# A change to a kernel

A Trainium2 kernel in raw Bass. Each change is traced through the code before it is run; then its result is given, and at the end why.

## The inputs

From the reference program:

~~~python
D_MODEL = 2048
BATCH = 1
SEQ = 256
DEPTH = 1
DEC_BATCH = 8
DEC_SEQ = 8
PAST_LEN = 1024
PAGE_SIZE = 128
HEAD_DIM = 64
ATT_HEADS = (D_MODEL // 2) // HEAD_DIM
ATT_GROUPS = ATT_HEADS // 4
ATT_HPG = ATT_HEADS // ATT_GROUPS
ATT_WIDTH = ATT_HEADS * HEAD_DIM
KV_WIDTH = ATT_GROUPS * HEAD_DIM
N_BRANCH = 3
CMP_BLOCK = 32
CMP_STRIDE = 16
CMP_RATIO = CMP_BLOCK // CMP_STRIDE
CMP_HIDDEN = 256
SEL_BLOCK = 64
N_SEL = 8
WINDOW = 512
Q_BLOCK = 128
HG_KEY = 128
HG_VAL = 128
HG_HEADS = (D_MODEL // 2) // HG_VAL
HG_WIDTH = HG_HEADS * HG_VAL
HG_CHUNK = 64
MIX_WIDTH = ATT_WIDTH + HG_WIDTH
D_FF = 256 * ((8 * D_MODEL // 3 + 255) // 256)
N_BUCKETS = 32
MAX_DISTANCE = 1024
EPS = 1e-6
IN_SPLITS = (ATT_WIDTH, 2 * N_BRANCH * KV_WIDTH, N_BRANCH * ATT_HEADS,
             HG_HEADS * HG_KEY, HG_HEADS * HG_KEY, HG_WIDTH, HG_WIDTH)
D_IN = sum(IN_SPLITS)
kernel_name = 'nsa_hgrn2_macaron_decode_step'
~~~

The reference program's inputs, by name, type and shape:

~~~text
x_prompt: float32 [1, 256, 2048]
x_sample: float32 [8, 8, 2048]
cache_cmp_kv: float32 [1, 80, 128, 2, 4, 64]
cache_slc_kv: float32 [1, 80, 128, 2, 4, 64]
state_win_kv: float32 [1, 8, 512, 2, 4, 64]
state_hgrn: float32 [1, 8, 8, 128, 128]
page_table: int32 [8, 8]
rel_bias_table: float32 [32, 16]
hgrn_lower_bound: float32 [2, 1024]
norm_ffn1: float32 [1, 2048]
w_ffn1_gate_up: float32 [1, 2048, 11264]
w_ffn1_down: float32 [1, 5632, 2048]
norm_mix: float32 [1, 2048]
w_in: float32 [1, 2048, 6704]
q_norm: float32 [1, 4, 4, 64]
k_norm: float32 [1, 3, 4, 64]
w_cmp1: float32 [1, 2, 2, 1024, 256]
b_cmp1: float32 [1, 2, 256]
w_cmp2: float32 [1, 2, 256, 64]
b_cmp2: float32 [1, 2, 64]
attn_out_norm: float32 [1, 1024]
hgrn_out_norm: float32 [1, 8, 128]
w_out: float32 [1, 2048, 2048]
norm_ffn2: float32 [1, 2048]
w_ffn2_gate_up: float32 [1, 2048, 11264]
w_ffn2_down: float32 [1, 5632, 2048]
~~~

## The kernel

This version passes the check below. Parts that the changes do not touch are left out, as marked.

~~~python
from contextlib import ExitStack
import numpy as np
import concourse.bass as bass
from concourse import mybir
F32 = mybir.dt.float32
F32R = mybir.dt.float32r
I32 = mybir.dt.int32
ALU = mybir.AluOpType
ACT = mybir.ActivationFunctionType
AX = mybir.AxisListType
P = 128
D = 2048
KT = D // P
TP, NB, TS = 256, 8, 8
T = TP + NB * TS
DFF = 5632
GROUPS = 2
# ... lines 18 to 20 left out
NPG = PAST // PAGE
HD, HEADS, G = 64, 16, 4
# ... lines 23 to 25 left out
HG = 8
# ... lines 27 to 31 left out
C_CP = C_CS + TS * 64
C_ALL = C_CP + TP * 16
NKS = 1616
# ... lines 35 to 40 stand in the diff
        self.make = make
    def __missing__(self, name):
        self[name] = self.make("s_" + name)
        return self[name]
class Chain:
    def __init__(self, eng, sem):
        self.eng, self.sem, self.base, self.k, self.mark = eng, sem, 0, 0, 0
    def __call__(self, ins):
        ins.then_inc(self.sem, 1)
        self.k += 1
        self.eng.wait_ge(self.sem, self.base + self.k)
# ... lines 52 to 57 left out
def build(nc, io, scr):
    ctx = ExitStack()
    with ctx:
        BASE = 16512
        KB = 1024
        def at(name, off, shape, dt=F32):
            n = 4
            for d in shape[1:]:
                n *= d
            assert off * KB + n <= 207.8 * KB, (name, off, n)
            return nc.alloc_sbuf_tensor_at(name, shape, dt, offset=BASE + -(-int(off * KB) // 32) * 32)
        s = Sems(lambda n: ctx.enter_context(nc.semaphore(n)))
        bank = [ctx.enter_context(nc.psum_tensor(f"bank{i}", [P, 512], F32)) for i in range(8)]
        ident = at("ident", 0, [P, P])
        ones = at("ones", 0.5, [P, P])
        pair_ones = at("pair_ones", 1, [P, P])
        same_gt = at("same_gt", 1.5, [P, P])
        gain1 = at("gain1", 2, [P, KT])
# ... lines 76 to 81 left out
        b1c = at("b1c", 2.3125, [P, 4])
        b2k = at("b2k", 2.34375, [P, 1])
        b2v = at("b2v", 2.375, [64, HD])
        eps_c = at("eps_c", 2.625, [P, 1])
# ... lines 86 to 89 left out
        table = at("table", 3.09375, [33, HEADS])
        ptab = at("ptab", 3.1875, [1, NB * NPG], I32)
# ... lines 92 to 94 left out
        kcs = at("kcs", 4.125, [P, 2, NB * 64])
        vcs = at("vcs", 8.125, [64, NB, G * HD])
        xt = at("xt", 16.125, [P, KT, T])
        xh = at("xh", 36.125, [P, KT, T], F32R)
        xl = at("xl", 56.125, [P, KT, T], F32R)
# ... lines 100 to 105 left out
        sq = at("sq", 195.2, [P, 4, T])
# ... lines 107 to 110 left out
        sqsum = at("sqsum", 202.95, [P, T])
        rt = at("rt", 204.25, [P, T])
        rs = at("rs", 206.5, [P, T])
# ... lines 114 to 120 left out
        xh2 = at("xh2", 140.125, [P, KT, T], F32R)
        xl2 = at("xl2", 160.125, [P, KT, T], F32R)
# ... lines 123 to 142 stand in the diff
        w1p = at("w1p", 90.125, [P, 2, 2, 8, 256])
        chp = at("chp", 122.125, [P, 8, 66])
# ... lines 145 to 187 left out
        am = at("am", 68.125, [P, HG, 64])
        ebl = at("ebl", 67.5, [P, HG, NB])
# ... lines 190 to 196 stand in the diff
        dn = lambda f, g: dict(kind="dn", f=f, g=g, n=2 * KT, body=8, size=HALF * P, m=P)
        phases = [ph(0, g) for g in range(GROUPS) for ph in (gu, dn)]
        phases += [dict(kind="in", t0=0, n=20, body=4, size=D, m=P, col=0),
# ... lines 200 to 204 left out
        for k, ph in enumerate(phases):
# ... lines 206 to 212 left out
        FFN1, MIX_IN, MIX_OUT, FFN2 = phases[:4], phases[4:7], phases[7:8], phases[8:]
        FFN1[-1]["norm"], MIX_OUT[0]["norm"] = 1, 2
        FIRST = dict(h=(hh, hl), sg=sg, ht=ht, tg=tg, tu=tu, rs=rs)
        SECOND = dict(h=(hh2, hl2), sg=sg2, ht=ht2, tg=tg2, tu=tu2, rs=rs2)
# ... lines 217 to 223 stand in the diff
            iters = ph["n"] // ph["body"]
            if ph["norm"]:
                for i in range(iters):
                    do(i, i == iters - 1)
                return
            if iters > 1:
                with eng.Fori(0, iters - 1) as i:
                    do(i, False)
            do(iters - 1, True)
# ... lines 233 to 245 left out
        def load_weights(sp, ph):
            def do(i, last):
                for j in range(ph["body"]):
                    a = ph["n0"] + j
                    sp.wait_ge(s["lo_ready"], a + 1 + ph["body"] * i)
                    dst = wraw[:, a % RAW, 0:ph["size"]].rearrange("p (k m) -> p k m", m=ph["m"])
                    sp.dma_start(dst, w_src(ph, i, j)).then_inc(s[f"raw{a % RAW}"], 16)
            steps(sp, ph, do)
        def split_hi(act, ph, a, i, size):
            act.wait_ge(s[f"raw{a % RAW}"], 16 * (a // RAW + 1) + 16 * (ph["body"] // RAW) * i)
            act.wait_ge(s["tile_done"], a + 1 + ph["body"] * i)
            act.activation(whi[:, a % 2, 0:size], wraw[:, a % RAW, 0:size], ACT.Copy).then_inc(s["hi_ready"], 1)
        def split_lo(dve, ph, a, i, size):
            dve.wait_ge(s["hi_ready"], a + 1 + ph["body"] * i)
            dve.tensor_tensor(wlo[:, a % 2, 0:size], wraw[:, a % RAW, 0:size], whi[:, a % 2, 0:size].bitcast(F32),
                              ALU.subtract).then_inc(s["lo_ready"], 1)
        def size_after(ph, j, last):
            return ph["next"] if last and j == ph["body"] - 1 else ph["size"]
        def act_phase(act, ph):
            def do(i, last):
                for j in range(ph["body"]):
                    a = ph["n0"] + j
                    if size := size_after(ph, j, last):
                        split_hi(act, ph, a + 1, i, size)
                    if ph["kind"] == "gu" and j % 2 == 0:
                        k = ph["pair0"] + j // 2
                        act.wait_ge(s["tg_ready"], k + 1 + 2 * i)
                        act.wait_ge(s["ev"], ph["ev0"] - 1 + j // 2 + 2 * i)
                        act.activation(ph["b"]["sg"][:, k % 2, :], ph["b"]["tg"][:, k % 2, :], ACT.Silu
                                       ).then_inc(s["sg_ready"], 1)
                    if ph["norm"] and (ph["kind"] == "out" or j % 2):
                        q = j if ph["kind"] == "out" else j // 2
# ... lines 278 to 284 stand in the diff
            def do(i, last):
                for j in range(ph["body"]):
# ... lines 287 to 334 left out
        def pe_phase(pe, ph):
            def do(i, last):
                for j in range(ph["body"]):
# ... lines 338 to 348 left out
                    for k in range(kts):
# ... lines 350 to 356 left out
                        mm = pe.matmul(b, wlo[:, a % 2, c], h[:, kk, :], start=False, stop=end)
                    mm.then_inc(s["tile_done"], 1)
            if ph["kind"] == "dn":
                pe.wait_ge(s["ev"], ph["ev0"])
            steps(pe, ph, do)
        def act_split_x(act, k, t):
            hi, lo = NORMS[k]["x"]
            act.activation(hi[:, t, :], xt[:, t, :], ACT.Copy, scale=NORMS[k]["gain"][:, t:t + 1]).then_inc(s["nxh"], 1)
        def dve_split_x(dve, k, t):
            hi, lo = NORMS[k]["x"]
            dve.wait_ge(s["nxh"], KT * k + t + 1)
# ... lines 368 to 410 stand in the diff
        TOK = [(0, P), (P, P), (2 * P, NB * TS)]
        def pe_compress_rows(pe, u, v, src, nch, ready, count):
# ... lines 413 to 427 stand in the diff
                    for j in range(8):
# ... lines 429 to 439 stand in the diff
            else:
                nb, cw = (2, 64) if nch == P else (1, 16)
                for g in range(G):
                    for b in range(nb):
                        o = (g * nb + b) * HD
                        for et in range(2):
                            c0 = g * nch + b * cw
# ... lines 447 to 478 stand in the diff
            for g2 in range(2):
                c = slice(g2 * nch, (g2 + 1) * nch)
                dve.scalar_tensor_tensor(out=dst(g2), in0=kq[0][:, c], scalar=gain_k[:, g2:g2 + 1], in1=kq[3][:, c],
                                         op0=ALU.mult, op1=ALU.mult).then_inc(s["c_kc"], 1)
        def dve_compress_values(dve, u, nch, i):
            dve.wait_ge(s["c_2"], u + 1)
            if nch == P:
                src = bank[7][0:64, :].rearrange("p (g b d) -> p b g d", g=4, b=2)
                for b in range(2):
                    dve.tensor_tensor(vcs[:, bass.ds(2 * i + b, 1), :].rearrange("p o (g d) -> p (o g) d", d=HD),
                                      src[:, b], b2v[:, :].unsqueeze(1).to_broadcast([64, 4, HD]),
                                      ALU.add).then_inc(s["c_vc"], 1)
            else:
# ... lines 492 to 507 stand in the diff
        def act_qk(act):
            act.activation(gsig[:, 0:TP], proj[0:48, T_GATE, 0:TP], ACT.Sigmoid).then_inc(s["g_sig"], 1)
# ... lines 510 to 512 left out
            for x in range(len(QK) + 1):
                if x < len(QK):
                    if x >= 2:
                        act.wait_ge(s["m_ss"], x - 1)
                    act.activation(msq[:, x % 2, :], proj[:, QK[x], :], ACT.Square).then_inc(s["m_sq"], 1)
                if x >= 1:
# ... lines 519 to 521 left out
                    act.activation(mrt[:, (x - 1) % 2, :], bank[(x - 1) % 2][:, 0:T], ACT.Sqrt, scale=1.0 / HD,
                                   bias=eps_c[:, 0:1]).then_inc(s["m_rt"], 1)
# ... lines 524 to 597 left out
        def mix_sync(sp):
# ... lines 599 to 622 left out
            for b in range(NB):
                sp.dma_start(io["o_win_sample"][0, b, 512 - TS:512].rearrange("t v g d -> t (v g d)"),
                             kvt[TS * b:TS * b + TS, 2, 1024:1536]).then_inc(s["kv_out"], 16)
            sp.wait_ge(s["g_sig"], 2)
            sp.dma_start(scr["gates"], gsig[:, TP:T]).then_inc(s["gs_out"], 16)
            sp.wait_ge(s["gs_out"], 16)
# ... lines 629 to 640 stand in the diff
                             ).then_inc(s["tb_ld"], 16)
            for h in range(HEADS):
                r = slice(TS * h, TS * h + TS)
                sp.dma_start(bbr[r, 0:1032], bias_ap(h * C_ALL + 120, [[1, TS], [1, 1032]])).then_inc(s["bb_ld"], 16)
                sp.dma_start(bbr[r, 1032:1552], bias_ap(h * C_ALL + C_WIN, [[1, TS], [1, 520]])).then_inc(s["bb_ld"], 16)
                sp.dma_start(bbr[r, 1552:1616], bias_ap(h * C_ALL + C_CS, [[64, TS], [1, 64]])).then_inc(s["bb_ld"], 16)
            sp.wait_ge(s["a_o"], 16)
            with sp.Fori(0, NB) as b:
                for k in range(NPG):
                    page = sp.value_load(ptab[0:1, bass.ds(NPG * b + k, 1)], min_val=0, max_val=cache_slc.shape[0] - 1)
# ... lines 651 to 655 left out
            sp.wait_ge(s["s_o"], 4 * NB + 1)
# ... lines 657 to 673 left out
        UNITS = [(i, g) for i in range(2) for g in range(G)]
# ... lines 675 to 884 left out
            def do(b, last):
                act.wait_ge(s["s_cm"], b + 1)
                exp(2, 1552, 1616).then_inc(s["s_ce"], 1)
                act.wait_ge(s["s_wm"], b + 1)
                exp(1, 1032, 1552).then_inc(s["s_e"], 1)
                if not last:
                    keys(b + 1)
                act.wait_ge(s["s_sm"], b + 1)
                exp(0, 0, 1032).then_inc(s["s_e"], 1)
                for r in (0, 2):
                    act.wait_ge(s["s_ptr"], 4 * b + r + 1)
                    act.activation(pts[:, r * 512:(r + 1) * 512], bank[r % 2][:, :], ACT.Copy).then_inc(s["s_eva"], 1)
# ... lines 897 to 993 left out
        CH, SUB = 64, 16
        NC = TP // CH
# ... lines 996 to 1353 left out
        def mix_dve(dve):
            link = Chain(dve, s["dve_chain"])
            dve.wait_ge(s["ev"], EV_IN)
# ... lines 1357 to 1364 left out
            dve.sem_inc(s["s_add"], 1)
            dve.sem_inc(s["s_o"], 1)
# ... lines 1367 to 1370 left out
        def mix_pool(pool):
            pool.wait_ge(s["ev"], EV_IN)
            pool.memset(q2[:, :, :, :, :].rearrange("p a b c t -> p (a b c t)"), 0.0).then_inc(s["q2_zero"], 1)
            pool.memset(chp[:, :, 64:66], 0.0).then_inc(s["chp_pad"], 1)
            pool_gates(pool)
# ... lines 1376 to 1432 stand in the diff
            for ph in MIX_OUT + FFN2:
                load_weights(sp, ph)
            mix_sync_end(sp)
# ... lines 1436 to 1441 stand in the diff
                (b2v[:, :], io["b_cmp2"][0, 1].unsqueeze(0).to_broadcast([64, HD])),
                (gain1[:, :], io["norm_ffn1"][0].rearrange("(k p) -> p k", p=P)),
# ... lines 1444 to 1447 left out
                (gain_att[:, :], io["attn_out_norm"][0].rearrange("(k p) -> p k", p=P)),
                (gain_hg[:, :], io["hgrn_out_norm"][0].rearrange("h d -> d h")),
# ... lines 1450 to 1491 stand in the diff
            for ph in MIX_IN:
                act_phase(act, ph)
            mix_act(act)
            split_hi(act, MIX_OUT[0], MIX_OUT[0]["n0"], 0, D)
            for ph in MIX_OUT:
                act_phase(act, ph)
# ... lines 1498 to 1546 stand in the diff
            dve_norm(dve, 1)
# ... lines 1548 to 1553 left out
            dve.wait_ge(s["ev"], FFN2[0]["ev0"])
# ... lines 1555 to 1606 stand in the diff
         ('o_hgrn_sample', (1, NB, HG, P, P))]
def _constants():
# ... lines 1609 to 1619 left out
    seen = np.concatenate([full >= 0, (win >= 0) & (win < 512),
                           np.tile(np.arange(64) < 63, TS), (cp >= 0) & np.tile(np.arange(16) < 15, TP)])
    onehot = np.zeros((33, C_ALL), np.float32)
    onehot[np.where(seen, bucket(dist), 32), np.arange(C_ALL)] = 1.0
# ... lines 1624 to 1630 left out
    cst, bst = 16 * np.arange(64)[:, None], 64 * np.arange(17)[None]
    ov = np.clip(np.minimum(cst + 32, bst + 64) - np.maximum(cst, bst), 0, None) / 32
# ... lines 1633 to 1644 stand in the diff
    for name, shape in _OUTS:
        io[name] = nc.dram_tensor(name, shape, F32, kind="ExternalOutput").ap()
    scr = {"bias": nc.dram_tensor("scratch_bias", (HEADS, C_ALL), F32, kind="Internal").ap(),
# ... lines 1648 to 1651 stand in the diff
~~~

## The check

Each version is built for the chip and then run in the instruction-level simulator with its race detector on. The run must end, and the outputs must be finite and agree with the reference within bounds. A version can fail by a data race, a semaphore race, a deadlock, NaN or inf, wrong values, a read of memory that it has not written, or a refusal by the build. The simulator fills memory that was never written with NaN and refuses most reads of bytes that still belong to an earlier tile.

## Change 1, to the kernel above

~~~diff
--- before.py
+++ after.py
@@ -35,6 +35,7 @@
 RAW = 4
 SLOTS = 5
 N_SMALL = 21
+NB_ROWS = -(-C_ALL // 512)
 class Sems(dict):
     def __init__(self, make):
         super().__init__()
@@ -123,20 +124,20 @@
         hl2 = at("hl2", 180.125, [P, FG, T], F32R)
         sq2 = at("sq2", 180.125, [P, 4, T])
         sqsum2 = at("sqsum2", 185.25, [P, T])
-        w1 = at("w1", 36.125, [P, 2, 2, 8, 256])
-        rows = at("rows", 68.125, [P, 2, 16, 256])
-        ch = [at(f"ch{v}", 100.125 + 16.25 * v, [P, 8, 520]) for v in range(2)]
-        rows_g = at("rows_g", 140.125, [P, 2, G, 16 * HD])
-        hc = at("hc", 132.75, [P, 2, 512])
-        w2 = at("w2", 136.75, [P, 2, 2, HD])
-        kraw = at("kraw", 189, [P, 256])
-        ksq = at("ksq", 190, [P, 256])
-        krt = at("krt", 191, [P, 256])
-        krs = at("krs", 201.2, [P, 256])
-        kq_s = [kraw, ksq, krt, krs]
-        xin = at("xin", 140.125, [P, 3, D])
+        brow = at("brow", 36.125, [HEADS, C_ALL])
+        w1raw = at("w1raw", 76.125, [P, 8, 2, 256])
+        pages = [at(f"pages{k}", 92.125 + 16 * k, [P, 16, G, 8, 8]) for k in range(2)]
+        sq0 = at("sq0", 124.125, [P, 4, T])
+        sqsum0 = at("sqsum0", 129.25, [P, T])
+        rt0 = at("rt0", 130.5, [P, T])
+        hc = at("hc", 132.125, [P, 2, 512])
+        kq_s = [at(f"kq_s{k}", 136.125 + k, [P, 256]) for k in range(4)]
+        w1h = at("w1h", 140.125, [P, 8, 2, 256], F32R)
+        w1l = at("w1l", 156.125, [P, 8, 2, 256], F32R)
+        chh = at("chh", 172.125, [P, 8, 520], F32R)
+        chl = at("chl", 188.375, [P, 8, 520], F32R)
+        w2 = at("w2", 204.75, [P, 2, 2, HD])
         onehot = at("onehot", 172.125, [33, C_ALL])
-        brow = at("brow", 197.125, [HEADS, 2, 512])
         q2 = at("q2", 36.125, [P, 2, 2, 4, T])
         kvt = at("kvt", 56.125, [P, 3, 12 * P])
         rows_p = at("rows_p", 74.125, [16, G, 16 * HD])
@@ -190,7 +191,6 @@
         ebc = at("ebc", 67.75, [P, 4, HG])
         vm_ = at("vm", 116.125, [64, 2, NB, P])
         s0 = at("s0", 36.125, [P, SLOTS, NB, P])
-        so = at("so", 76.125, [P, 3, D])
         block = ctx.enter_context(nc.Block())
         X = lambda a: a.rearrange("p a b -> p (a b)")
         gu = lambda f, g: dict(kind="gu", f=f, g=g, n=2 * FG, body=4, size=D, m=P)
@@ -217,7 +217,7 @@
         for ph in phases:
             ph["b"] = SECOND if ph.get("f") else FIRST
             ph["x"] = (xh2, xl2) if ph.get("f") else (xh, xl)
-        NORMS = [dict(x=(xh, xl), sq=sq, sum=sqsum, rt=rt, rs=rs, gain=gain1),
+        NORMS = [dict(x=(xh, xl), sq=sq0, sum=sqsum0, rt=rt0, rs=rs, gain=gain1),
                  dict(x=(xh, xl), sq=sq, sum=sqsum, rt=rt, rs=rs, gain=gain_mix),
                  dict(x=(xh2, xl2), sq=sq2, sum=sqsum2, rt=rt2, rs=rs2, gain=gain2)]
         def steps(eng, ph, do):
@@ -278,7 +278,7 @@
                         m = 4 * i + q
                         act.wait_ge(s["ev"], ph["ev0"] + m + 1)
                         act_split_x(act, ph["norm"], m)
-                        act.wait_ge(s["nsum"], KT * (ph["norm"] - 1) + m + 1)
+                        act.wait_ge(s["nsum"], KT * ph["norm"] + m + 1)
                         act.activation(NORMS[ph["norm"]]["sq"][:, q, :], xt[:, m, :], ACT.Square).then_inc(s["nsq"], 1)
             steps(act, ph, do)
         def dve_phase(dve, ph):
@@ -368,43 +368,25 @@
             dve.scalar_tensor_tensor(out=lo[:, t, :], in0=xt[:, t, :], scalar=NORMS[k]["gain"][:, t:t + 1],
                                      in1=hi[:, t, :].bitcast(F32), op0=ALU.mult, op1=ALU.subtract).then_inc(s["nxl"], 1)
         def act_norm(act, k):
-            if k == 0:
-                for t in range(KT):
-                    act_split_x(act, 0, t)
-                    if t >= 4:
-                        act.wait_ge(s["nss"], t - 3)
-                    act.activation(sq[:, t % 4, :], xt[:, t, :], ACT.Square).then_inc(s["nsq"], 1)
-            act.wait_ge(s["nss"], KT + k)
-            act.activation(NORMS[k]["rt"][:, :], bank[4][:, 0:T], ACT.Sqrt, scale=1.0 / D, bias=eps_c[:, 0:1]
+            act.wait_ge(s["nss"], k + 1)
+            act.activation(NORMS[k]["rt"][:, :], bank[6][:, 0:T], ACT.Sqrt, scale=1.0 / D, bias=eps_c[:, 0:1]
                            ).then_inc(s["nrt"], 1)
         def pe_norm(pe, k):
-            if k == 0:
-                for t in range(KT):
-                    pe.wait_ge(s["nsq"], t + 1)
-                    pe.matmul(bank[4][:, 0:T], ones[:, :], sq[:, t % 4, :], start=t == 0, stop=t == KT - 1
-                              ).then_inc(s["nss"], 1)
-            else:
-                pe.wait_ge(s["nsum"], KT * k + 4)
-                pe.matmul(bank[4][:, 0:T], ones[:, :], NORMS[k]["sum"][:, :], start=True, stop=True).then_inc(s["nss"], 1)
-            pe.wait_ge(s["nxl"], KT * (k + 1))
-        def pool_squares(pool, ph):
-            k = ph["norm"]
-            pool.wait_ge(s["ev"], ph["ev0"])
+            pe.wait_ge(s["nsum"], KT * (k + 1) + 4)
+            pe.matmul(bank[6][:, 0:T], ones[:, :], NORMS[k]["sum"][:, :], start=True, stop=True).then_inc(s["nss"], 1)
+        def pool_squares(pool, k):
+            if k:
+                pool.wait_ge(s["ev"], (FFN1[-1], MIX_OUT[0])[k - 1]["ev0"])
             if k == 2:
                 pool.wait_ge(s["x_mix"], KT)
             total, sq_ = NORMS[k]["sum"], NORMS[k]["sq"]
             pool.memset(total[:, :], 0.0).then_inc(s["sq_zero"], 1)
-            pool.wait_ge(s["sq_zero"], k)
-            def do(i, last):
-                for q in range(4):
-                    pool.wait_ge(s["nsq"], KT * k + q + 1 + 4 * i)
-                    pool.wait_ge(s["nsum"], KT * (k - 1) + 4 + q + 4 * i)
-                    pool.tensor_tensor(total[:, :], total[:, :], sq_[:, q, :], ALU.add).then_inc(s["nsum"], 1)
-            steps(pool, ph, do)
+            pool.wait_ge(s["sq_zero"], k + 1)
+            for t in range(KT):
+                pool.wait_ge(s["nsq"], KT * k + t + 1)
+                pool.wait_ge(s["nsum"], KT * k + 4 + t)
+                pool.tensor_tensor(total[:, :], total[:, :], sq_[:, t % 4, :], ALU.add).then_inc(s["nsum"], 1)
         def dve_norm(dve, k):
-            if k == 0:
-                for t in range(KT):
-                    dve_split_x(dve, 0, t)
             dve.wait_ge(s["nrt"], k + 1)
             dve.reciprocal(NORMS[k]["rs"][:, :], NORMS[k]["rt"][:, :]).then_inc(s["nrs"], 1)
             dve.wait_ge(s["nrs"], k + 1)
@@ -413,15 +395,14 @@
             pe.wait_ge(s[ready], count)
             for j in range(8):
                 b = bank[j % 4]
-                pe.wait_ge(s["c_ev" + "ad"[j % 2]], 4 * u + j // 2 + 1)
+                pe.wait_ge(s["c_ev" + "ad"[j % 2]], 4 * (u - 8) + j // 2 + 1)
                 for g in range(G):
-                    tr = pe.transpose(b[:, g * nch:(g + 1) * nch],
-                                      (src[0:nch, v, g] if nch == P else src[:, g])[:, j * P:(j + 1) * P], ident[0:nch, 0:nch])
+                    tr = pe.transpose(b[:, g * nch:(g + 1) * nch], src[:, g][:, j * P:(j + 1) * P], ident[0:nch, 0:nch])
                 tr.then_inc(s["c_tr"], 1)
         def pe_compress(pe, u, v, w1v, chv, hcv, w2v, nch):
             cols = 4 * nch
-            pe.wait_ge(s["c_eva"], 4 * u + 4 + 2)
-            pe.wait_ge(s["c_evd"], 4 * u + 4 + 2)
+            pe.wait_ge(s["c_eva"], 4 * (u - 8) + 4 + 2)
+            pe.wait_ge(s["c_evd"], 4 * (u - 8) + 4 + 2)
             for et in range(2):
                 pe.wait_ge(s["c_silu"], 2 * u + et + 1)
                 for r in range(2):
@@ -429,11 +410,13 @@
                         mm = pe.matmul(bank[4 + et][:, 0:cols], w1v[:, r, j, et * P:(et + 1) * P],
                                        chv[:, j, r:r + cols], start=(r, j) == (0, 0), stop=(r, j) == (1, 7))
                 mm.then_inc(s["c_h"], 1)
+            pe_compress_second(pe, u, v, hcv, w2v, nch)
+        def pe_compress_second(pe, u, v, hcv, w2v, nch):
             pe.wait_ge(s["c_silu"], 2 * u + 4)
             if v == 0:
                 for par in range(2):
                     for et in range(2):
-                        rhs = hcv[:, et, 0:cols].rearrange("p (g q c) -> p g q c", g=2, q=2)[:, :, par, :]
+                        rhs = hcv[:, et, 0:4 * nch].rearrange("p (g q c) -> p g q c", g=2, q=2)[:, :, par, :]
                         mm = pe.matmul(bank[6][64 * par:64 * par + 64, 0:2 * nch], w2v[:, 0, et, :], rhs,
                                        start=et == 0, stop=et == 1)
                 mm.then_inc(s["c_2"], 1)
@@ -447,32 +430,42 @@
                             mm = pe.matmul(bank[7][0:cw, o:o + HD], hcv[:, et, c0:c0 + cw], w2v[:, 1, et, :],
                                            start=et == 0, stop=et == 1)
                 mm.then_inc(s["c_2"], 1)
+        def key_sums(nch):
+            return bank[1][:, 0:256] if nch == P else bank[6][:, 256:256 + 2 * nch]
         def pe_compress_norm(pe, k, nch, kq):
             pe.wait_ge(s["c_sq"], k + 1)
-            pe.matmul(bank[6][:, 256:256 + 2 * nch], pair_ones[:, :], kq[1][:, 0:2 * nch], start=True, stop=True
+            pe.matmul(key_sums(nch), pair_ones[:, :], kq[1][:, 0:2 * nch], start=True, stop=True
                       ).then_inc(s["c_ss"], 1)
         def act_compress_rows(act, u, chv, nch):
             for j in range(0, 8, 2):
-                act.wait_ge(s["c_tr"], 8 * u + j + 17)
+                act.wait_ge(s["c_tr"], 8 * (u - 8) + j + 1)
                 act.activation(chv[:, j, 0:4 * nch], bank[j % 4][:, 0:4 * nch], ACT.Copy).then_inc(s["c_eva"], 1)
         def act_compress(act, u, v, hcv, nch):
             for et in range(2):
-                act.wait_ge(s["c_h"], 2 * u + et + 1)
+                act.wait_ge(s["c_h"], 2 * (u - 8) + et + 1)
                 act.activation(hcv[:, et, 0:4 * nch], bank[4 + et][:, 0:4 * nch], ACT.Silu,
                                bias=b1c[:, 2 * v + et:2 * v + et + 1]).then_inc(s["c_silu"], 1)
         def act_compress_norm(act, k, nch, kq):
+            act_compress_square(act, k, nch, kq)
+            act_compress_root(act, k, nch, kq)
+        def act_compress_square(act, k, nch, kq):
             act.wait_ge(s["c_kr"], k + 1)
             act.activation(kq[1][:, 0:2 * nch], kq[0][:, 0:2 * nch], ACT.Square).then_inc(s["c_sq"], 1)
+        def act_compress_root(act, k, nch, kq):
             act.wait_ge(s["c_ss"], k + 1)
-            act.activation(kq[2][:, 0:2 * nch], bank[6][:, 256:256 + 2 * nch], ACT.Sqrt, scale=1.0 / HD,
+            act.activation(kq[2][:, 0:2 * nch], key_sums(nch), ACT.Sqrt, scale=1.0 / HD,
                            bias=eps_c[:, 0:1]).then_inc(s["c_rt"], 1)
         def dve_compress(dve, u, v, chv, nch):
             for j in range(1, 8, 2):
-                dve.wait_ge(s["c_tr"], 8 * u + j + 17)
+                dve.wait_ge(s["c_tr"], 8 * (u - 8) + j + 1)
                 dve.tensor_copy(chv[:, j, 0:4 * nch], bank[j % 4][:, 0:4 * nch]).then_inc(s["c_evd"], 1)
         def dve_compress_keys(dve, u, k, nch, dst, kq):
+            dve_compress_bias(dve, u, nch, kq)
+            dve_compress_scale(dve, k, nch, dst, kq)
+        def dve_compress_bias(dve, u, nch, kq):
             dve.wait_ge(s["c_2"], u + 1)
             dve.tensor_scalar(kq[0][:, 0:2 * nch], bank[6][:, 0:2 * nch], b2k[:, 0:1], None, ALU.add).then_inc(s["c_kr"], 1)
+        def dve_compress_scale(dve, k, nch, dst, kq):
             dve.wait_ge(s["c_rt"], k + 1)
             dve.reciprocal(kq[3][:, 0:2 * nch], kq[2][:, 0:2 * nch]).then_inc(s["c_rs"], 1)
             dve.wait_ge(s["c_rs"], k + 1)
@@ -492,16 +485,138 @@
                 dve.tensor_tensor(vcp[:, :].rearrange("p (g d) -> p g d", d=HD),
                                   bank[7][0:16, 0:256].rearrange("p (g d) -> p g d", d=HD),
                                   b2v[0:16, :].unsqueeze(1).to_broadcast([16, 4, HD]), ALU.add).then_inc(s["c_vc"], 1)
-        def cached_units(eng, rows_of, rest):
-            rows_of(0, 0)
-            with eng.Fori(0, 3) as i:
-                for v in range(2):
-                    rows_of(2 * i + v + 1, 1 - v)
-                    rest(i, v)
-            rows_of(7, 1)
-            rest(3, 0)
-            rest(3, 1)
-        cache_cmp = io["cache_cmp_kv"][0].rearrange("n (c r) v g d -> n c r v (g d)", r=16)
+        UNITS_C = 8
+        def x_tiles(u):
+            return range(KT * (u - 1) // 6, KT * u // 6) if 1 <= u <= 6 else range(0)
+        def sync_cached(sp):
+            def unit(u):
+                v, i = u // 4, u % 4
+                for k in range(16):
+                    page = sp.value_load(ptab[0:1, 16 * i + k:16 * i + k + 1], min_val=0, max_val=cache_cmp.shape[0] - 1)
+                    if k == 0 and u >= 2:
+                        sp.wait_ge(s["c_lo"], 8 * (u - 1))
+                    sp.dma_start(pages[u % 2][:, k].rearrange("p g j c -> p (g j c)"),
+                                 cache_cmp[bass.ds(page, 1), v].rearrange("n p e -> (n p) e")
+                                 ).then_inc(s[f"rows_ld{u % 2}"], 16)
+            def first_layer(v, half):
+                return sp.dma_start(w1raw[:, 4 * half:4 * half + 4].rearrange("p j r e -> p (j r e)"),
+                                    io["w_first"][v, :, 2048 * half:2048 * half + 2048])
+            sp.dma_start(ident[:, :], io["c_ident"]).then_inc(s["ld_ident"], 16)
+            sp.dma_start(ptab[:, :], io["page_table"].rearrange("b n -> (b n)").unsqueeze(0)).then_inc(s["ld_pt"], 16)
+            first_layer(0, 0).then_inc(s["w1_ld0"], 16)
+            sp.wait_ge(s["ld_pt"], 16)
+            unit(0)
+            first_layer(0, 1).then_inc(s["w1_ld1"], 16)
+            sp.dma_start(xt[:, :, :], io["x_t"].rearrange("(k p) t -> p k t", p=P)).then_inc(s["ld_x"], 16)
+            for u in range(1, UNITS_C):
+                unit(u)
+                if u == 2:
+                    for half in range(2):
+                        sp.wait_ge(s["w1_lo"], 8)
+                        first_layer(1, half).then_inc(s[f"w1_ld{half}"], 16)
+        def act_first_layer(act, v, j):
+            act.wait_ge(s[f"w1_ld{j // 4}"], 16 * v + 16)
+            if v:
+                act.wait_ge(s["c_j"], 8 * 3 + j + 1)
+            act.activation(w1h[:, j], w1raw[:, j], ACT.Copy).then_inc(s["w1_hi"], 1)
+        def dve_first_layer(dve, v, j):
+            dve.wait_ge(s["w1_hi"], 8 * v + j + 1)
+            dve.tensor_tensor(w1l[:, j], w1raw[:, j], w1h[:, j].bitcast(F32), ALU.subtract
+                              ).then_inc(s["w1_lo"], 1)
+        def page_columns(u, j):
+            return pages[u % 2][:, :, :, j, :].rearrange("p n g c -> p g n c")
+        def chunk_columns(a, j):
+            return a[:, j, 0:512].rearrange("p (g n c) -> p g n c", g=G, n=16)
+        def act_cached(act):
+            for u in range(UNITS_C + 1):
+                for t in x_tiles(u):
+                    if t == 0:
+                        act.wait_ge(s["ld_x"], 16)
+                        act.wait_ge(s["b_out"], 16)
+                    act_split_x(act, 0, t)
+                    act.wait_ge(s["nsum"], t + 1)
+                    act.activation(sq0[:, t % 4, :], xt[:, t, :], ACT.Square).then_inc(s["nsq"], 1)
+                for j in range(8) if u < UNITS_C else ():
+                    if u % 4 == 0:
+                        act_first_layer(act, u // 4, j)
+                    if j == 0:
+                        act.wait_ge(s[f"rows_ld{u % 2}"], 256 * (u // 2) + 256)
+                    if u:
+                        act.wait_ge(s["c_j"], 8 * (u - 1) + j + 1)
+                    act.activation(chunk_columns(chh, j), page_columns(u, j), ACT.Copy).then_inc(s["c_hi"], 1)
+                if u == UNITS_C - 1:
+                    act_norm(act, 0)
+                    act.wait_ge(s["c_lo"], 8 * UNITS_C)
+                    split_hi(act, FFN1[0], 0, 0, D)
+                if u:
+                    act.wait_ge(s["c_j"], 8 * u)
+                    if u >= 2:
+                        act.wait_ge(s["c_2"], u - 1)
+                    for et in range(2):
+                        act.activation(hc[:, et, :], bank[cached_bank(u - 1) + et][:, :], ACT.Silu,
+                                       bias=b1c[:, 2 * ((u - 1) // 4) + et:2 * ((u - 1) // 4) + et + 1]
+                                       ).then_inc(s["c_silu"], 1)
+                if 3 <= u < 7:
+                    act_compress_root(act, u - 3, P, kq_s)
+                if 2 <= u < 6:
+                    act_compress_square(act, u - 2, P, kq_s)
+        def cached_bank(u):
+            return 4 - 2 * (u % 2)
+        def dve_cached(dve):
+            for u in range(UNITS_C + 2):
+                for t in x_tiles(u):
+                    dve_split_x(dve, 0, t)
+                for j in range(8) if u < UNITS_C else ():
+                    if u % 4 == 0:
+                        dve_first_layer(dve, u // 4, j)
+                    dve.wait_ge(s["c_hi"], 8 * u + j + 1)
+                    dve.tensor_tensor(chunk_columns(chl, j), page_columns(u, j), chunk_columns(chh, j).bitcast(F32),
+                                      ALU.subtract).then_inc(s["c_lo"], 1)
+                if u == UNITS_C - 1:
+                    dve_norm(dve, 0)
+                    split_lo(dve, FFN1[0], 0, 0, D)
+                if 3 <= u < 7:
+                    c = slice((u - 3) * P, (u - 2) * P)
+                    dve_compress_scale(dve, u - 3, P, lambda g2: kcs[:, g2, c], kq_s)
+                if 2 <= u < 6:
+                    if u > 2:
+                        dve.wait_ge(s["c_kc"], 2 * (u - 2))
+                    dve_compress_bias(dve, u - 2, P, kq_s)
+                elif u >= 6:
+                    dve_compress_values(dve, u - 2, P, u - 6)
+        def pe_cached(pe):
+            for u in range(UNITS_C):
+                b0 = cached_bank(u)
+                if u >= 2:
+                    pe.wait_ge(s["c_silu"], 2 * u)
+                for j in range(8):
+                    if u % 4 == 0:
+                        pe.wait_ge(s["w1_lo"], 2 * u + j + 1)
+                    pe.wait_ge(s["c_lo"], 8 * u + j + 1)
+                    for r in range(2):
+                        for et in range(2):
+                            e = slice(et * P, (et + 1) * P)
+                            hi, lo = chh[:, j, r:r + 512], chl[:, j, r:r + 512]
+                            pe.matmul(bank[b0 + et][:, :], w1h[:, j, r, e], hi, start=(j, r) == (0, 0), stop=False)
+                            pe.matmul(bank[b0 + et][:, :], w1h[:, j, r, e], lo, start=False, stop=False)
+                            mm = pe.matmul(bank[b0 + et][:, :], w1l[:, j, r, e], hi, start=False, stop=(j, r) == (7, 1))
+                    mm.then_inc(s["c_j"], 1)
+                if u == UNITS_C - 1:
+                    pe_norm(pe, 0)
+                if u:
+                    pe_cached_second(pe, u - 1)
+                if 2 <= u < 6:
+                    if u > 2:
+                        pe.wait_ge(s["c_rt"], u - 2)
+                    pe_compress_norm(pe, u - 2, P, kq_s)
+            pe_cached_second(pe, UNITS_C - 1)
+        def pe_cached_second(pe, u):
+            if 0 < u < 4:
+                pe.wait_ge(s["c_kr"], u)
+            if u > 4:
+                pe.wait_ge(s["c_vc"], 2 * (u - 4))
+            pe_compress_second(pe, u, u // 4, hc, w2, P)
+        cache_cmp = io["cache_cmp"]
         cache_slc = io["cache_slc_kv"][0].rearrange("n t v g d -> n t v (g d)")
         QK = list(range(8)) + [T_SLC, T_SLC + 1, T_WIN, T_WIN + 1]
         EV_IN = MIX_IN[-1]["ev1"]
@@ -629,12 +744,12 @@
             for k, br in enumerate((1, 2, 0)):
                 sp.dma_start(gates_s[:, k, :], scr["gates"].rearrange("(r h) (t b) -> r (h t) b", r=3, b=NB)[br]
                              ).then_inc(s["gs_ld"], 16)
-            sp.wait_ge(s["c_tr"], 8 * 9 + 16)
+            sp.wait_ge(s["c_tr"], 8)
             for g in range(G):
                 sp.dma_start(rows_p[:, g, :].rearrange("c (r d) -> c r d", d=HD), prompt_rows[:, :, 1, g, :]
                              ).then_inc(s["rows_p"], 16)
             sp.wait_ge(s["c_vc"], 9)
-            sp.wait_ge(s["b_all"], 1)
+            sp.wait_ge(s["b_out"], 16)
             sp.dma_start(tb[:, :, :], bias_ap(0, [[1, P], [C_ALL, HEADS], [1, 256]])).then_inc(s["tb_ld"], 16)
             for i in range(2):
                 sp.dma_start(cpb[:, i, :, :], bias_ap(C_CP + i * P * 16, [[16, P], [C_ALL, HEADS], [1, 16]])
@@ -1376,57 +1491,16 @@
             pool_sample(pool)
             pool_hgrn(pool)
             pool_mixnorm(pool)
-        def out_group(idx):
-            return idx // 4, idx % 4
-        def pe_out(pe):
-            pe.wait_ge(s["ev"], phases[-1]["ev1"])
-            for idx in range(12):
-                i, q = out_group(idx)
-                t0, nt = TOK[i]
-                if idx >= 4:
-                    pe.wait_ge(s["y_ev" + "ad"[idx % 2]], idx // 2 - 1)
-                for k in range(4):
-                    tr = pe.transpose(bank[idx % 4][0:nt, k * P:(k + 1) * P], xt[:, 4 * q + k, t0:t0 + nt], ident[:, :])
-                tr.then_inc(s["y_tr"], 1)
-        def copy_out(eng, par, copy):
-            for idx in range(par, 12, 2):
-                i, q = out_group(idx)
-                nt = TOK[i][1]
-                eng.wait_ge(s["y_tr"], idx + 1)
-                copy(so[0:nt, i, q * 512:(q + 1) * 512], bank[idx % 4][0:nt, :]).then_inc(s["y_ev" + "ad"[par]], 1)
         def mix_sync_end(sp):
-            for i, (t0, nt) in enumerate(TOK):
-                sp.wait_ge(s["y_eva"], 2 * i + 2)
-                sp.wait_ge(s["y_evd"], 2 * i + 2)
-                dst = io["o_y_prompt"][0, t0:t0 + nt] if i < 2 else io["o_y_sample"].rearrange("b t d -> (b t) d")
-                sp.dma_start(dst, so[0:nt, i, :]).then_inc(s["y_out"], 16)
-            sp.wait_ge(s["y_out"], 48)
-        def mix_act_end(act):
-            copy_out(act, 0, lambda o, a: act.activation(o, a, ACT.Copy))
-        def mix_dve_end(dve):
-            copy_out(dve, 1, dve.tensor_copy)
-        def mix_pe_end(pe):
-            pe_out(pe)
+            for m0, m1 in ((0, 8), (8, 12), (12, 14), (14, 15), (15, 16)):
+                sp.wait_ge(s["ev"], phases[-1]["ev0"] + m1)
+                sp.dma_start(io["o_y"].rearrange("(k p) t -> p k t", p=P)[:, m0:m1], xt[:, m0:m1, :]).then_inc(s["y_out"], 16)
+            sp.wait_ge(s["y_out"], 16 * 5)
         @block.sync
         def _(sp):
-            sp.dma_start(ident[:, :], io["c_ident"]).then_inc(s["ld_ident"], 16)
-            sp.dma_start(ptab[:, :], io["page_table"].rearrange("b n -> (b n)").unsqueeze(0)).then_inc(s["ld_pt"], 16)
-            sp.wait_ge(s["ld_pt"], 16)
-            with sp.Fori(0, 4) as i:
-                for v in range(2):
-                    for k in range(16):
-                        page = sp.value_load(ptab[0:1, bass.ds(16 * i + k, 1)], min_val=0,
-                                             max_val=cache_cmp.shape[0] - 1)
-                        if k == 0:
-                            sp.wait_ge(s["rows_re"], 2 * i + v + 1)
-                        sp.dma_start(rows[8 * k:8 * k + 8, v, :, :],
-                                     cache_cmp[bass.ds(page, 1), :, :, v, :].rearrange("n c r e -> (n c) r e")
-                                     ).then_inc(s[f"rows_ld{v}"], 16)
-            sp.wait_ge(s["c_tr"], 8 * 8 + 16)
-            for i, (t0, nt) in enumerate(TOK):
-                src = io["x_prompt"][0, t0:t0 + nt] if i < 2 else io["x_sample"].rearrange("b t d -> (b t) d")
-                sp.dma_start(xin[0:nt, i, :], src).then_inc(s["ld_x"], 16)
-            sp.wait_ge(s["c_vc"], 8)
+            sync_cached(sp)
+            sp.wait_ge(s["w1_lo"], 16)
+            sp.wait_ge(s["c_lo"], 8 * (UNITS_C - 1))
             for ph in FFN1 + MIX_IN:
                 load_weights(sp, ph)
             mix_sync(sp)
@@ -1436,6 +1510,7 @@
         @block.scalar
         def _(act):
             small = [
+                (table[0:32, :], io["rel_bias_table"]), (onehot[:, :], io["c_onehot"]),
                 (w2[:, :, :, :].rearrange("p v t d -> p (v t) d"), io["w_cmp2"][0].rearrange("v (t p) d -> p (v t) d", p=P)),
                 (b1c[:, :], io["b_cmp1"][0].rearrange("v (t p) -> p (v t)", p=P)),
                 (b2k[0:64, :], io["b_cmp2"][0, 0].unsqueeze(1)), (b2k[64:128, :], io["b_cmp2"][0, 0].unsqueeze(1)),
@@ -1450,42 +1525,21 @@
                 (lowb[:, :, :], io["hgrn_lower_bound"].rearrange("l (h p) -> p l h", p=P)),
                 (same_gt[:, :], io["c_same"]), (pair_ones[:, :], io["c_pair"]), (mask_s[:, :], io["c_mask"]),
                 (gsel[:, :], io["c_seq"]), (caus[:, 0:64], io["c_causal"]), (overlap[:, :], io["c_overlap"]),
-                (table[0:32, :], io["rel_bias_table"]),
-                (onehot[:, :], io["c_onehot"]),
             ]
-            for dst, src in small:
-                act.dma_start(dst, src, allow_slow_non_contiguous=True).then_inc(s["ld_small"], 16)
+            for n, (dst, src) in enumerate(small):
+                act.dma_start(dst, src, allow_slow_non_contiguous=True).then_inc(s["ld_table" if n < 2 else "ld_small"], 16)
             assert len(small) == N_SMALL
-            act.dma_start(w1[:, :, :, :, :].rearrange("p v r j e -> p (v r) j e"),
-                          io["w_cmp1"][0].rearrange("v r (j p) e -> p (v r) j e", p=P)).then_inc(s["ld_w1"], 16)
-            act.wait_ge(s["ld_small"], 16 * N_SMALL)
-            act.wait_ge(s["consts"], 5)
-            for k in range(-(-C_ALL // 512)):
+            for k in range(NB_ROWS):
                 nk = min(512, C_ALL - 512 * k)
                 act.wait_ge(s["b_mm"], k + 1)
-                if k >= 2:
-                    act.wait_ge(s[f"b_out{k % 2}"], 16 * (k // 2))
-                act.activation(brow[:, k % 2, 0:nk], bank[k % 2][0:HEADS, 0:nk], ACT.Copy).then_inc(s["b_row"], 1)
-                act.wait_ge(s["b_row"], k + 1)
-                act.dma_start(scr["bias"][:, 512 * k:512 * k + nk], brow[:, k % 2, 0:nk]).then_inc(s[f"b_out{k % 2}"], 16)
+                act.activation(brow[:, 512 * k:512 * k + nk], bank[k % 2][0:HEADS, 0:nk], ACT.Copy).then_inc(s["b_row"], 1)
+            act.wait_ge(s["b_row"], NB_ROWS)
+            act.dma_start(scr["bias"], brow[:, :]).then_inc(s["b_out"], 16)
             act.sem_inc(s["c_eva"], 2)
             act.sem_inc(s["c_silu"], 2)
-            def act_unit(i, v):
-                act_compress(act, 2 * i + v, v, hc, P)
-                if v == 0:
-                    act_compress_norm(act, i, P, kq_s)
-            cached_units(act, lambda u, v: act_compress_rows(act, u, ch[v], P), act_unit)
-            for k in range(KT):
-                act.wait_ge(s["x_tr"], k + 1)
-                act.activation(xt[:, k, :], bank[k % 4][:, 0:T], ACT.Copy).then_inc(s["x_ready"], 1)
-            for k in range(2):
-                act.wait_ge(s[f"b_out{k}"], 16 * ((-(-C_ALL // 512) + 1 - k) // 2))
-            act.sem_inc(s["b_all"], 1)
-            act.wait_ge(s["c_kc"], 8)
-            act.wait_ge(s["x_ready"], KT)
-            act.wait_ge(s["c_vc"], 8)
-            split_hi(act, FFN1[0], 0, 0, D)
-            act_norm(act, 0)
+            act.wait_ge(s["ld_small"], 16 * (N_SMALL - 2))
+            act.wait_ge(s["consts"], 3)
+            act_cached(act)
             for ph in FFN1:
                 act_phase(act, ph)
             act_norm(act, 1)
@@ -1498,49 +1552,33 @@
             act_norm(act, 2)
             for ph in FFN2:
                 act_phase(act, ph)
-            mix_act_end(act)
         @block.gpsimd
         def _(pool):
             pool.memset(table[32:33, :], NEG).then_inc(s["consts"], 1)
             pool.wait_ge(s["consts"], 1)
             pool.memset(ones[:, :], 1.0).then_inc(s["consts"], 1)
             pool.memset(eps_c[:, :], EPS).then_inc(s["consts"], 1)
-            pool.memset(ch[0][:, :, 512:520], 0.0).then_inc(s["consts"], 1)
-            pool.memset(ch[1][:, :, 512:520], 0.0).then_inc(s["consts"], 1)
-            pool.wait_ge(s["consts"], 5)
-            pool.sem_inc(s["rows_re"], 2)
-            with pool.Fori(0, 4) as i:
-                for v in range(2):
-                    pool.wait_ge(s[f"rows_ld{v}"], 256 * i + 256)
-                    pool.wait_ge(s["c_tr"], 16 * i + 8 * v + 8)
-                    view = rows[:, v].rearrange("p r (g d) -> p g r d", d=HD)
-                    pool.tensor_tensor(rows_g[:, v].rearrange("p g (r d) -> p g r d", d=HD), view,
-                                       ones[:, 0:64].unsqueeze(1).unsqueeze(1).to_broadcast([P, G, 16, HD]), ALU.mult
-                                       ).then_inc(s["rows_re"], 1)
+            pool.sem_inc(s["nsum"], 4)
+            pool_squares(pool, 0)
             for b in range(NB):
                 pool.dma_start(io["o_win_sample"][0, b, 0:512 - TS].rearrange("t v g d -> t (v g d)"),
                                io["state_win_kv"][0, b, TS:512].rearrange("t v g d -> t (v g d)")
                                ).then_inc(s["win_moved"], 16)
-            pool.sem_inc(s["nsum"], 4)
-            pool_squares(pool, FFN1[-1])
+            pool_squares(pool, 1)
             mix_pool(pool)
-            pool_squares(pool, MIX_OUT[0])
+            pool_squares(pool, 2)
             pool.wait_ge(s["win_moved"], 16 * NB)
         @block.vector
         def _(dve):
             dve.sem_inc(s["c_evd"], 2)
             dve.sem_inc(s["lo_ready"], 4)
             dve.sem_inc(s["ev"], 4)
-            dve.wait_ge(s["consts"], 5)
-            dve.wait_ge(s["ld_small"], 16 * N_SMALL)
-            def dve_unit(i, v):
-                if v == 0:
-                    dve_compress_keys(dve, 2 * i, i, P, lambda g2: kcs[:, g2, bass.ds(i * P, P)], kq_s)
-                else:
-                    dve_compress_values(dve, 2 * i + 1, P, i)
-            cached_units(dve, lambda u, v: dve_compress(dve, u, v, ch[v], P), dve_unit)
-            split_lo(dve, FFN1[0], 0, 0, D)
-            dve_norm(dve, 0)
+            dve.wait_ge(s["consts"], 3)
+            dve.wait_ge(s["ld_small"], 16 * (N_SMALL - 2))
+            dve.wait_ge(s["b_mm"], NB_ROWS)
+            for a in (chh, chl):
+                dve.memset(a[:, :, 512:520].bitcast(F32), 0.0).then_inc(s["ch_pad"], 1)
+            dve_cached(dve)
             for ph in FFN1:
                 dve_phase(dve, ph)
             dve.wait_ge(s["ev"], MIX_IN[0]["ev0"])
@@ -1555,52 +1593,41 @@
             dve_norm(dve, 2)
             for ph in FFN2:
                 dve_phase(dve, ph)
-            mix_dve_end(dve)
         @block.tensor
         def _(pe):
             pe.sem_inc(s["tile_done"], 2)
-            pe.sem_inc(s["c_tr"], 16)
-            pe.wait_ge(s["ld_ident"], 16)
-            pe.wait_ge(s["ld_small"], 16 * N_SMALL)
-            pe.wait_ge(s["consts"], 5)
-            for k in range(-(-C_ALL // 512)):
+            pe.wait_ge(s["ld_table"], 32)
+            pe.wait_ge(s["consts"], 3)
+            for k in range(NB_ROWS):
                 nk = min(512, C_ALL - 512 * k)
                 if k >= 2:
                     pe.wait_ge(s["b_row"], k - 1)
                 pe.matmul(bank[k % 2][0:HEADS, 0:nk], table[:, :], onehot[:, 512 * k:512 * k + nk], start=True, stop=True
                           ).then_inc(s["b_mm"], 1)
-            pe.wait_ge(s["b_row"], -(-C_ALL // 512))
-            pe.wait_ge(s["ld_w1"], 16)
-            def pe_unit(i, v):
-                pe_compress(pe, 2 * i + v, v, w1[:, v], ch[v], hc, w2, P)
-                if v == 0:
-                    pe_compress_norm(pe, i, P, kq_s)
-            cached_units(pe, lambda u, v: pe_compress_rows(pe, u, v, rows_g, P, "rows_re", u + 3), pe_unit)
-            pe.wait_ge(s["ld_x"], 48)
-            for k in range(KT):
-                if k >= 4:
-                    pe.wait_ge(s["x_ready"], k - 3)
-                for i, (t0, nt) in enumerate(TOK):
-                    tr = pe.transpose(bank[k % 4][:, t0:t0 + nt], xin[0:nt, i, k * P:(k + 1) * P], ident[0:nt, 0:nt])
-                tr.then_inc(s["x_tr"], 1)
-            pe_norm(pe, 0)
+            pe.wait_ge(s["b_row"], NB_ROWS)
+            pe.wait_ge(s["ld_ident"], 16)
+            pe.wait_ge(s["ld_small"], 16 * (N_SMALL - 2))
+            pe.wait_ge(s["ch_pad"], 2)
+            pe_cached(pe)
+            pe.wait_ge(s["nxl"], KT)
             for ph in FFN1:
                 pe_phase(pe, ph)
             pe_norm(pe, 1)
+            pe.wait_ge(s["nxl"], 2 * KT)
             for ph in MIX_IN:
                 pe_phase(pe, ph)
             mix_pe(pe)
             for ph in MIX_OUT:
                 pe_phase(pe, ph)
             pe_norm(pe, 2)
+            pe.wait_ge(s["nxl"], 3 * KT)
             for ph in FFN2:
                 pe_phase(pe, ph)
-            mix_pe_end(pe)
-_INS = ['x_prompt', 'x_sample', 'cache_cmp_kv', 'cache_slc_kv', 'state_win_kv', 'state_hgrn', 'page_table',
+_INS = ['cache_slc_kv', 'state_win_kv', 'state_hgrn', 'page_table',
         'rel_bias_table', 'hgrn_lower_bound', 'norm_ffn1', 'w_ffn1_gate_up', 'w_ffn1_down', 'norm_mix', 'w_in',
         'q_norm', 'k_norm', 'w_cmp1', 'b_cmp1', 'w_cmp2', 'b_cmp2', 'attn_out_norm', 'hgrn_out_norm', 'w_out',
         'norm_ffn2', 'w_ffn2_gate_up', 'w_ffn2_down']
-_OUTS = [('o_y_prompt', (1, TP, D)), ('o_y_sample', (NB, TS, D)), ('o_cmp_prompt', (1, 1, TP, 2, G, HD)),
+_OUTS = [('o_y', (D, T)), ('o_cmp_prompt', (1, 1, TP, 2, G, HD)),
          ('o_slc_prompt', (1, 1, TP, 2, G, HD)), ('o_win_prompt', (1, 1, TP, 2, G, HD)),
          ('o_hgrn_prompt', (1, 1, HG, P, P)), ('o_cmp_sample', (1, NB, TS, 2, G, HD)),
          ('o_slc_sample', (1, NB, TS, 2, G, HD)), ('o_win_sample', (1, NB, 512, 2, G, HD)),
@@ -1633,12 +1660,18 @@
     ov[63] = 0
     return {"c_ident": np.eye(P, dtype=np.float32), "c_same": same, "c_pair": pair, "c_mask": mask.astype(np.float32),
             "c_seq": seq, "c_causal": causal, "c_overlap": ov.astype(np.float32), "c_onehot": onehot}
+def _layouts(inputs):
+    x = np.concatenate([np.asarray(inputs[n]).reshape(-1, D) for n in ("x_prompt", "x_sample")])
+    c = np.asarray(inputs["cache_cmp_kv"])[0].reshape(-1, 8, 8, 2, 2, G, HD)
+    w = np.asarray(inputs["w_cmp1"])[0].reshape(2, 2, 8, P, 256)
+    return [("w_first", np.ascontiguousarray(w.transpose(0, 3, 2, 1, 4).reshape(2, P, 4096))), ("x_t", np.ascontiguousarray(x.T)),
+            ("cache_cmp", np.ascontiguousarray(c.transpose(0, 4, 3, 6, 5, 2, 1).reshape(-1, 2, P, G * 64)))]
 def kernel(**inputs):
     import concourse.bacc as _bacc
     from concourse.bass_utils import run_bass_kernel_spmd as _run
     nc = _bacc.Bacc("TRN2", target_bir_lowering=False, num_devices=1)
     arrays, io = {}, {}
-    named = [(n, np.ascontiguousarray(inputs[n])) for n in _INS] + list(_constants().items())
+    named = [(n, np.ascontiguousarray(inputs[n])) for n in _INS] + list(_constants().items()) + _layouts(inputs)
     for name, a in named:
         arrays[f"in_{name}"] = a
         io[name] = nc.dram_tensor(f"in_{name}", a.shape, mybir.dt.from_np(a.dtype), kind="ExternalInput").ap()
@@ -1648,4 +1681,5 @@
            "gates": nc.dram_tensor("scratch_gates", (48, NB * TS), F32, kind="Internal").ap()}
     build(nc, io, scr)
     r = _run(nc, [arrays], core_ids=[0])
-    return tuple(r.results[0][name] for name, _ in _OUTS)
+    y = np.ascontiguousarray(r.results[0]["o_y"].T)
+    return (y[:TP].reshape(1, TP, D), y[TP:].reshape(NB, TS, D)) + tuple(r.results[0][name] for name, _ in _OUTS[1:])
~~~

### Trace

1. Hunks in order.
   - `NB_ROWS` is added.
   - Layout: whole `brow` at 36.125; `w1raw`, `pages`, `sq0`, `sqsum0`, `rt0`, `hc`, `kq_s` in 76–140; `w1h`, `w1l`, `chh`, `chl`, `w2` above; `so` is removed.
   - `NORMS[0]` takes the new buffers. Square counts shift by KT, and the norm sum moves from bank 4 to bank 6.
   - Prompt compression is rebased by `u - 8`; `pe_compress_second` and the norm halves are split out; key sums use bank 1 for cached units.
   - `sync_cached`, `act_cached`, `dve_cached` and `pe_cached` replace `cached_units`.
   - `mix_sync` waits change: `c_tr` 8, `b_out` 16.
   - The output becomes a transposed `o_y` DMA.
   - Small loads are split into `ld_table`/`ld_small`; bias rows leave in one DMA.
   - Pool, vector and tensor prologues change; `_layouts` is added on the host.

2. Space. `chl` starts at 188.375 and takes 8*520*4 = 16,640 bytes, ending at 204.625 KiB. `w2` starts at 204.75 and takes 1,024 bytes, ending at 205.75, below `rs` at 206.5. In bytes that is 210,688 against a limit of about 212,787, and `rs` ends at 207.75 as before. `sq0` ends at 129.125, `sqsum0` at 130.5, `rt0` at 131.75, `hc` at 136.125 and the last `kq_s` at 140.125. No two of these overlap.

3. Does `onehot` (from 172.125) get overwritten early by `chh`/`chl`? Vector pads only after `dve.wait_ge(s["b_mm"], NB_ROWS)`. Scalar waits `b_mm` up to NB_ROWS in its row loop. All bias matmuls have then read it. `brow` overlaps `xh`, and possibly `xl`. Scalar waits `b_out` 16 at t == 0, and vector's `xl` follows `nxh`. Both are covered.

4. Host layouts. The cache reshapes to (n, c, j, rr, v, g, d) and transposes to (n, v, rr, d, g, j, c). Partition rr*64+d with block j equals the old flattened column r*64+d, r = 2j+rr. `page_columns` gives (g, n, c), 4*16*8 = 512 columns, the old (g, chunk) order. `w_first` is (v, p, j, r, e); half 0 is j 0..3, 2048 values, matching `w1raw[:, 0:4]`. The values agree.

5. Page slots. Unit 2 waits `c_lo` 8, so unit 0 is finished in slot 0; unit 7 waits 48, so unit 5 is finished. `c_lo` follows `c_hi`, so scalar's read is covered too. `rows_ld0` waits are 256, 512, 768, 1024, each unit 16*16. Unit u+2 cannot issue before unit u was consumed, so no later DMA can fill an earlier count. The Trainium skill on DMA warns of exactly that mixing; here the `c_lo` wait excludes it.

6. First-layer weights. v=1 raw loads wait `w1_lo` 8. Scalar overwrites `w1h[:, j]` after `c_j` 24+j+1, the last matmul of unit 3 on block j. Vector's `w1l` write follows `w1_hi`. PE waits `w1_lo` 2*4+j+1 = 9+j at unit 4. SP reaches those loads after `unit(2)`, which needs only `c_lo` 8; no cycle.

7. Chunk buffers. Scalar at unit u waits `c_j` 8(u-1)+j+1 before `chh[:, j]`; vector follows `c_hi`. PE reads `r:r+512`, so column 512 at r=1. It is zeroed by the `ch_pad` memsets, which PE awaits. The memset writes through `.bitcast(F32)` into an F32R tensor; whether the builder wants a rounded producer is not shown, and the Trainium skill does not say. Zero has no low bits in any case.

8. Accumulation. Units alternate banks 4,5 and 2,3. `start` is true only for the first hi product of j=0, r=0 in each bank; later hi, lo and w1l products add. At u=2 PE waits `c_silu` 4 = 2 seeded + 2 from unit 0; at u=7, 14 = 2 + 12, units 0..5. Bank reuse is ordered.

9. `hc` and banks 6, 7. Scalar for unit u-1 waits `c_2` u-1, so the previous second layer has read `hc`. Second layer 3 waits `c_kr` 3; units 5, 6, 7 wait `c_vc` 2, 4, 6, with two increments per value unit. Is bank 6 free for `pe_norm(0)` at u=7? At u=5 PE waited `c_sq` 4, which follows `c_kr` 4, vector's last key read. That closes it.

10. Key norm. For k, vector bias waits `c_kc` 2k, after scale(k-1). Root(k) cannot overwrite `kq[2]` before reciprocal(k-1), since root(k) needs `c_ss`, `c_sq`, `c_kr` of k. Bank 1 is rewritten after `c_rt` k. `kq[1]` is rewritten after root(k-1), hence after the PE read.

11. Deadlock at a middle trip, u=3. Scalar's chunks need PE unit 2's matmuls; silu(2) needs second(1), from PE's trip 2. Root(0) needs norm(0), also trip 2. Vector scale(0) follows root(0), bias(1) needs `c_2` 2, then scalar square(1), PE second(2) needing `c_kr` 2, and norm(1). Each wait points backwards. Last trip: vector's `dve_norm(0)` needs `nrt`, scalar needs `nss`, PE needs `nsum` 20 from Pool, all before PE's second(6), which waits `c_vc` 4 from vector afterwards. After the loop second(7) waits `c_vc` 6, from vector trip 8, needing `c_2` 7 only. No cycle.

12. Norm counts. x tiles are 0-1, 2-4, 5-7, 8-9, 10-12, 13-15. Scalar waits `nsum` t+1; with 4 seeded, t=4 needs 5, Pool's add of tile 0. For norm 1, m=4 needs 16+5 = 21 = 4+16+1. PE waits 20, 36, 52 and `nss` becomes 1, 2, 3. `sq_zero` k+1 matches. The three `nxl` waits removed from `pe_norm` reappear before the phases.

13. Hand-over to FFN1. The lines placing `wraw`, `whi`, `wlo` are left out. If they fill 76–140, as the old buffers around them suggest, SP waits `w1_lo` 16 and `c_lo` 56, freeing `w1raw` and `pages0`. Scalar waits `c_lo` 64 for `pages1`; split_lo 0 follows `dve_norm(0)`, freeing `sqsum0` and `rt0`; split_lo 1 follows `c_2` 8, freeing `hc`. `w2` overlaps `rt`, written only by `act_norm(1)`, after PE's FFN1. Whether prompt compression has its own second-layer weights is in left-out lines; the old `w2` at 136.75 lay in the same working area.

14. Prompt counts. Seeds of 2 on `c_eva`/`c_evd`: unit 8, j=4 needs 3, after j=0's eviction. `c_tr` starts at 0, and 8 equals the old 88 less 16 and 64. `c_h` restarts at 0, while `c_silu` stands at 18, as `2*u+et+1` requires. `c_sq`, `c_ss`, `c_kr`, `c_rt` stand at 4 for k=4.

15. Prologue and output. Two DMAs give `ld_table` 32; 19 give `ld_small`. `consts` reaches 3. For output, `ev0 + m1` follows the count scalar uses for residual tile m; five DMAs give 80, nothing writes `xt` later, and the host transposes back. `o_y` covers 16 tiles.

16. Weighing. No fault is established. The riskiest new accesses are the overlaid weight buffers and `chh` reuse; the latter is closed by `act.wait_ge(s["c_j"], 8 * (u - 1) + j + 1)`. Residual doubt rests on the F32 memset into F32R bytes, the hidden placements and the unseen banks beside bank 6. The forecast is a pass.

Verdict before the run: it passes the check (chance of passing: 80 in 100).

### Result

The version passed the check. It also gave the right result on a Trainium2 chip.

## Why change 1 passed

A near version failed with a data race:

~~~text
RaceCondition: Single-core race (core 0)
WRITE(kq_s0_112) without proper synchronization with prior op READ(kq_s0_112) which is DVE instruction #53, but this WRITE is only synchronized with DVE instructions through #52.
[cut]
~~~

From that version to this one:

~~~diff
--- before.py
+++ after.py
@@ -370,9 +370,9 @@
         def act_norm(act, k):
             act.wait_ge(s["nss"], k + 1)
-            act.activation(NORMS[k]["rt"][:, :], bank[7][:, 0:T], ACT.Sqrt, scale=1.0 / D, bias=eps_c[:, 0:1]
+            act.activation(NORMS[k]["rt"][:, :], bank[6][:, 0:T], ACT.Sqrt, scale=1.0 / D, bias=eps_c[:, 0:1]
                            ).then_inc(s["nrt"], 1)
         def pe_norm(pe, k):
             pe.wait_ge(s["nsum"], KT * (k + 1) + 4)
-            pe.matmul(bank[7][:, 0:T], ones[:, :], NORMS[k]["sum"][:, :], start=True, stop=True).then_inc(s["nss"], 1)
+            pe.matmul(bank[6][:, 0:T], ones[:, :], NORMS[k]["sum"][:, :], start=True, stop=True).then_inc(s["nss"], 1)
         def pool_squares(pool, k):
             if k:
@@ -580,4 +580,6 @@
                     dve_compress_scale(dve, u - 3, P, lambda g2: kcs[:, g2, c], kq_s)
                 if 2 <= u < 6:
+                    if u > 2:
+                        dve.wait_ge(s["c_kc"], 2 * (u - 2))
                     dve_compress_bias(dve, u - 2, P, kq_s)
                 elif u >= 6:
~~~

The tightest place is `kq_s[0]`. In `dve_cached`, `dve_compress_scale` for key unit k-1 ends with two `scalar_tensor_tensor` reads of `kq[0]`, and `dve_compress_bias` for unit k writes it next on the same engine. The bias's own wait, `c_2`, comes from PE and says nothing about those reads. The added `dve.wait_ge(s["c_kc"], 2 * (u - 2))` does: at u=3 it needs 2, at u=5 it needs 6, and each unit adds 2.

The near version lacked that line. Its message names a write of `kq_s0_112` ordered only through DVE #52 while the read is #53. The only printed write of `kq_s[0]` is the bias. Counting vector's data instructions from the two memsets, #52 is the reciprocal of `dve_compress_scale` at u=3, which the `c_rs` wait covers. #53 is then the `g2` = 0 read, the first of the two reads that nothing covers, and the writer is the bias of key unit 1. The rule comes from the message: queue order on the vector engine does not satisfy the detector. The skill measures only read-after-write there, not this write-after-read.

The other differing lines move the norm sum from bank 7 to bank 6. At u=7 PE issues `pe_norm` after unit 5's values went to bank 7, and vector reads them only after `dve_norm(dve, 0)`, so bank 7 would likely have been overwritten (not run alone). Bank 6 is free, since PE already waited for `c_sq` 4, which follows `c_kr` 4.

The trace in hindsight. The forecast was right. Step 10 decided it: "vector bias waits `c_kc` 2k, after scale(k-1)" is the very order the near version lacked. Step 9 closed the bank 6 question through `c_sq` 4. Step 13 rested on left-out placements of `wraw`, `whi`, `wlo` and the prompt's second-layer weights, and step 16 left other bank users open; the pass settles these for the check, and the right chip result supports them. Step 7's doubt about the memset through `.bitcast(F32)` into `chh` and `chl` is settled: the build accepts it. Step 16 named the weight overlays and `chh` reuse as riskiest, while the near failure lay in `kq_s`.

To carry over. When a software-pipelined loop reuses a scratch buffer on one engine, check that a wait or an explicit drain before the next overwrite covers the last read, even on that same engine. When a result moves to a PSUM bank, check that its previous contents have been evacuated at that trip.
